# Second block, layer norm and branch gates: the variance sum moves to the Vector engine, part of the weight splitting moves to GpSimd, and the ACT, DVE and PE orders are rearranged

A Trainium2 kernel in raw Bass, reviewed for correctness before it was run.

## The reference

~~~python
import jax, jax.numpy as jnp
from jax import lax
import numpy as np
D_MODEL = 1024
BATCH = 1
SEQ = 512
DEPTH = 2
N_HEADS = 16
HEAD_DIM = D_MODEL // N_HEADS
D_FF = -(-8 * D_MODEL // (3 * 256)) * 256
N_A_LAYERS = DEPTH // 2
N_B_LAYERS = DEPTH - N_A_LAYERS
BLOCK = 128
ROPE_THETA = 10000.0
NORM_EPS = 1e-6
DILATED_BRANCHES = ((128, 1), (512, 4), (2048, 16))
def _rmsnorm(h, g):
    hf = h.astype(jnp.float32)
    y = hf * lax.rsqrt(jnp.mean(hf * hf, axis=-1, keepdims=True) + NORM_EPS)
    return (y * g.astype(jnp.float32)).astype(h.dtype)
def _rope(a):
    s, d = a.shape[1], a.shape[3]
    inv_freq = ROPE_THETA ** (-jnp.arange(0, d, 2, dtype=jnp.float32) / d)
    ang = jnp.arange(s, dtype=jnp.float32)[:, None] * inv_freq[None, :]
    cos = jnp.cos(ang)[:, None, :]
    sin = jnp.sin(ang)[:, None, :]
    af = a.astype(jnp.float32)
    a1, a2 = af[..., : d // 2], af[..., d // 2:]
    return jnp.concatenate([a1 * cos - a2 * sin, a2 * cos + a1 * sin], axis=-1).astype(a.dtype)
def _swiglu(h, w_gate, w_up, w_down):
    return (jax.nn.silu(h @ w_gate) * (h @ w_up)) @ w_down
def _stick_breaking(q, k, v):
    b, s, h, d = q.shape
    nq = s // BLOCK
    scale = d ** -0.5
    kh = k.transpose(0, 2, 1, 3)
    vh = v.transpose(0, 2, 1, 3)
    qblk = q.reshape(b, nq, BLOCK, h, d).transpose(1, 0, 3, 2, 4)
    key_pos = jnp.arange(s)
    def one_block(args):
        qb, bi = args
        qpos = bi * BLOCK + jnp.arange(BLOCK)
        strict = key_pos[None, :] < qpos[:, None]
        z = jnp.einsum('bhqd,bhkd->bhqk', qb, kh).astype(jnp.float32) * scale
        log_stay = jnp.where(strict, jax.nn.log_sigmoid(-z), 0.0)
        log_after = lax.cumsum(log_stay, axis=3, reverse=True) - log_stay
        w = jnp.where(strict, jnp.exp(jax.nn.log_sigmoid(z) + log_after), 0.0)
        return jnp.einsum('bhqk,bhkd->bhqd', w, vh.astype(jnp.float32)).astype(q.dtype)
    out = lax.map(one_block, (qblk, jnp.arange(nq)))
    return out.transpose(1, 0, 3, 2, 4).reshape(b, s, h, d)
def _to_blocks(a, r):
    b, s, h, d = a.shape
    n = s // r
    nb = -(-n // BLOCK)
    a = a.reshape(b, n, r, h, d).transpose(0, 2, 3, 1, 4)
    a = jnp.pad(a, ((0, 0), (0, 0), (0, 0), (0, nb * BLOCK - n), (0, 0)))
    return a.reshape(b, r, h, nb, BLOCK, d)
def _from_blocks(a, s):
    b, r, h, nb, blk, e = a.shape
    n = s // r
    a = a.reshape(b, r, h, nb * blk, e)[:, :, :, :n]
    return a.transpose(0, 3, 1, 2, 4).reshape(b, s, h, e)
def _dilated_branch(qb, kb, vb, steps):
    nb = qb.shape[3]
    scale = qb.shape[-1] ** -0.5
    k_prev = jnp.concatenate([jnp.zeros_like(kb[:, :, :, :1]), kb[:, :, :, :-1]], axis=3)
    v_prev = jnp.concatenate([jnp.zeros_like(vb[:, :, :, :1]), vb[:, :, :, :-1]], axis=3)
    k_band = jnp.concatenate([k_prev, kb], axis=4)
    v_band = jnp.concatenate([v_prev, vb], axis=4)
    z = jnp.einsum('brhnqd,brhnkd->brhnqk', qb, k_band).astype(jnp.float32) * scale
    qi = jnp.arange(BLOCK)[:, None]
    kj = jnp.arange(2 * BLOCK)[None, :]
    dist = BLOCK + qi - kj
    key_idx = (jnp.arange(nb)[:, None, None] - 1) * BLOCK + kj[None]
    valid = (dist >= 0)[None] & (dist <= steps)[None] & (key_idx >= 0)
    z = jnp.where(valid, z, -jnp.inf)
    m = jnp.max(z, axis=-1, keepdims=True)
    p = jnp.exp(z - m)
    den = jnp.sum(p, axis=-1, keepdims=True)
    o = jnp.einsum('brhnqk,brhnkd->brhnqd', p, v_band.astype(jnp.float32)) / den
    lse = m + jnp.log(den)
    return o, lse
def _dilated_attention(q, kv_blocks):
    s = q.shape[1]
    outs, lses = [], []
    for (window, r), (kb, vb) in zip(DILATED_BRANCHES, kv_blocks):
        o, lse = _dilated_branch(_to_blocks(q, r), kb, vb, window // r)
        outs.append(_from_blocks(o, s))
        lses.append(_from_blocks(lse, s))
    wts = jax.nn.softmax(jnp.stack(lses, axis=0), axis=0)
    return jnp.sum(wts * jnp.stack(outs, axis=0), axis=0).astype(q.dtype)
def first_inputs(seed: int = 0) -> dict:
    key = jax.random.key(seed)
    ks = jax.random.split(key, 14)
    d, f = D_MODEL, D_FF
    nrm = lambda k, shape, fan: jax.random.normal(k, shape, jnp.float32) * fan ** -0.5
    gain = lambda k, shape: 1.0 + 0.02 * jax.random.normal(k, shape, jnp.float32)
    return {
        "x": jax.random.normal(ks[0], (BATCH, SEQ, d), jnp.float32),
        "norm_mix": gain(ks[1], (DEPTH, d)),
        "w_qkv_a": nrm(ks[2], (N_A_LAYERS, d, 3 * d), d),
        "w_o_a": nrm(ks[3], (N_A_LAYERS, d, d), d),
        "norm_kv": gain(ks[4], (d,)),
        "w_kv": nrm(ks[5], (d, 2 * d), d),
        "w_q_b": nrm(ks[6], (N_B_LAYERS, d, d), d),
        "w_o_b": nrm(ks[7], (N_B_LAYERS, d, d), d),
        "norm_ffn": gain(ks[8], (DEPTH, d)),
        "w_gate": nrm(ks[9], (DEPTH, d, f), d),
        "w_up": nrm(ks[10], (DEPTH, d, f), d),
        "w_down": nrm(ks[11], (DEPTH, f, d), f),
        "norm_final": gain(ks[12], (d,)),
    }
def first_block(x, norm_mix, w_qkv_a, w_o_a, norm_kv, w_kv, w_q_b, w_o_b,
              norm_ffn, w_gate, w_up, w_down, norm_final):
    b, s, d = x.shape
    h = x
    kv_blocks = None
    for layer in range(DEPTH):
        hn = _rmsnorm(h, norm_mix[layer])
        if layer < N_A_LAYERS:
            q, k, v = jnp.split(hn @ w_qkv_a[layer], 3, axis=-1)
            q = q.reshape(b, s, N_HEADS, HEAD_DIM)
            k = k.reshape(b, s, N_HEADS, HEAD_DIM)
            v = v.reshape(b, s, N_HEADS, HEAD_DIM)
            o = _stick_breaking(q, k, v).reshape(b, s, d)
            h = h + o @ w_o_a[layer]
        else:
            j = layer - N_A_LAYERS
            if layer == N_A_LAYERS:
                kv = _rmsnorm(h, norm_kv) @ w_kv
                ks_, vs_ = jnp.split(kv, 2, axis=-1)
                ks_ = _rope(ks_.reshape(b, s, N_HEADS, HEAD_DIM))
                vs_ = vs_.reshape(b, s, N_HEADS, HEAD_DIM)
                kv_blocks = tuple((_to_blocks(ks_, r), _to_blocks(vs_, r))
                                  for (_, r) in DILATED_BRANCHES)
            q = _rope((hn @ w_q_b[j]).reshape(b, s, N_HEADS, HEAD_DIM))
            o = _dilated_attention(q, kv_blocks).reshape(b, s, d)
            h = h + o @ w_o_b[j]
        h = h + _swiglu(_rmsnorm(h, norm_ffn[layer]), w_gate[layer], w_up[layer], w_down[layer])
    return _rmsnorm(h, norm_final)
DEPTH_2 = 1
CHUNK = 64
D_SHORT = D_MODEL
D_CONF = D_MODEL
SHORT_K = 3
CONF_K = 31
D_FF_2 = -(-8 * D_MODEL // (3 * 256)) * 256
N_MOD = 6
EPS = 1e-6
LN_EPS = 1e-5
SPLITS = (D_SHORT, 2 * D_SHORT, 3 * D_SHORT,
          3 * D_SHORT + D_CONF, 3 * D_SHORT + 2 * D_CONF,
          3 * D_SHORT + 2 * D_CONF + D_MODEL)
D_IN = 3 * D_SHORT + 2 * D_CONF + 2 * D_MODEL
def rms_norm(x, g):
    xf = x.astype(jnp.float32)
    y = xf * lax.rsqrt(jnp.mean(xf * xf, axis=-1, keepdims=True) + EPS)
    return (y * g.astype(jnp.float32)).astype(x.dtype)
def layer_norm(x, g, b):
    xf = x.astype(jnp.float32)
    mu = jnp.mean(xf, axis=-1, keepdims=True)
    var = jnp.mean(jnp.square(xf - mu), axis=-1, keepdims=True)
    y = (xf - mu) * lax.rsqrt(var + LN_EPS)
    return (y * g.astype(jnp.float32) + b.astype(jnp.float32)).astype(x.dtype)
def causal_dwconv(u, w):
    k, ch = w.shape
    return lax.conv_general_dilated(
        u, w.astype(u.dtype)[:, None, :], window_strides=(1,), padding=[(k - 1, 0)],
        dimension_numbers=('NWC', 'WIO', 'NWC'), feature_group_count=ch)
def second_inputs(seed: int = 0) -> dict:
    key = jax.random.key(seed)
    ks = jax.random.split(key, 20)
    n = jax.random.normal
    d = D_MODEL
    return {
        'x': n(ks[0], (BATCH, SEQ, d), jnp.float32),
        'c': n(ks[1], (BATCH, d), jnp.float32),
        'w_ada': n(ks[2], (DEPTH_2, d, N_MOD * d), jnp.float32) * (0.5 * d ** -0.5),
        'b_ada': n(ks[3], (DEPTH_2, N_MOD * d), jnp.float32) * 0.02,
        'norm_mix_g': 1.0 + 0.05 * n(ks[4], (DEPTH_2, d), jnp.float32),
        'w_in': n(ks[5], (DEPTH_2, d, D_IN), jnp.float32) * d ** -0.5,
        'conv_short_w': n(ks[6], (DEPTH_2, SHORT_K, D_SHORT), jnp.float32) * SHORT_K ** -0.5,
        'w_short_out': n(ks[7], (DEPTH_2, D_SHORT, d), jnp.float32) * D_SHORT ** -0.5,
        'conv_conf_w': n(ks[8], (DEPTH_2, CONF_K, D_CONF), jnp.float32) * CONF_K ** -0.5,
        'conv_conf_b': n(ks[9], (DEPTH_2, D_CONF), jnp.float32) * 0.02,
        'conf_ln_g': 1.0 + 0.05 * n(ks[10], (DEPTH_2, D_CONF), jnp.float32),
        'conf_ln_b': n(ks[11], (DEPTH_2, D_CONF), jnp.float32) * 0.02,
        'w_conf_out': n(ks[12], (DEPTH_2, D_CONF, d), jnp.float32) * D_CONF ** -0.5,
        'w_o': n(ks[13], (DEPTH_2, d, d), jnp.float32) * d ** -0.5,
        'norm_ffn_g': 1.0 + 0.05 * n(ks[14], (DEPTH_2, d), jnp.float32),
        'w_ffn_in': n(ks[15], (DEPTH_2, d, 2 * D_FF_2), jnp.float32) * d ** -0.5,
        'w_ffn_out': n(ks[16], (DEPTH_2, D_FF_2, d), jnp.float32) * D_FF_2 ** -0.5,
        'final_norm_g': 1.0 + 0.05 * n(ks[17], (d,), jnp.float32),
    }
def second_block(x, c, w_ada, b_ada, norm_mix_g, w_in, conv_short_w, w_short_out,
              conv_conf_w, conv_conf_b, conf_ln_g, conf_ln_b, w_conf_out, w_o,
              norm_ffn_g, w_ffn_in, w_ffn_out, final_norm_g):
    for l in range(DEPTH_2):
        mod = jax.nn.silu(c) @ w_ada[l] + b_ada[l]
        sh1, sc1, g1, sh2, sc2, g2 = jnp.split(mod[:, None, :], N_MOD, axis=-1)
        h = rms_norm(x, norm_mix_g[l]) * (1.0 + sc1) + sh1
        proj = jnp.einsum('bsd,de->bse', h, w_in[l])
        b_s, c_s, v_s, v_c, gl_c, gate_br = jnp.split(proj, SPLITS[:-1], axis=-1)
        y_a = b_s * causal_dwconv(c_s * v_s, conv_short_w[l])
        y_a = jnp.einsum('bsc,cd->bsd', y_a, w_short_out[l])
        u = v_c * jax.nn.sigmoid(gl_c)
        u = causal_dwconv(u, conv_conf_w[l]) + conv_conf_b[l]
        u = jax.nn.silu(layer_norm(u, conf_ln_g[l], conf_ln_b[l]))
        y_b = jnp.einsum('bsc,cd->bsd', u, w_conf_out[l])
        g_a, g_b = jnp.split(jax.nn.sigmoid(gate_br), 2, axis=-1)
        mix = jnp.einsum('bsd,de->bse', g_a * y_a + g_b * y_b, w_o[l])
        x = x + g1 * mix
        h2 = rms_norm(x, norm_ffn_g[l]) * (1.0 + sc2) + sh2
        a, bgate = jnp.split(jnp.einsum('bsd,df->bsf', h2, w_ffn_in[l]), 2, axis=-1)
        x = x + g2 * jnp.einsum('bsf,fd->bsd', jax.nn.silu(a) * bgate, w_ffn_out[l])
    return rms_norm(x, final_norm_g)
def setup_inputs(seed=0):
    out = dict(first_inputs(seed))
    for name, value in second_inputs(seed + 1).items():
        if name != "x":
            out[name + "_2"] = value
    return out
def reference(
    x, norm_mix, w_qkv_a, w_o_a, norm_kv, w_kv, w_q_b, w_o_b, norm_ffn, w_gate, w_up, w_down,
    norm_final, c_2, w_ada_2, b_ada_2, norm_mix_g_2, w_in_2, conv_short_w_2, w_short_out_2,
    conv_conf_w_2, conv_conf_b_2, conf_ln_g_2, conf_ln_b_2, w_conf_out_2, w_o_2, norm_ffn_g_2,
    w_ffn_in_2, w_ffn_out_2, final_norm_g_2,
):
    x = first_block(
        x, norm_mix, w_qkv_a, w_o_a, norm_kv, w_kv, w_q_b, w_o_b, norm_ffn, w_gate, w_up,
        w_down, norm_final,
    )
    return second_block(
        x, c_2, w_ada_2, b_ada_2, norm_mix_g_2, w_in_2, conv_short_w_2, w_short_out_2,
        conv_conf_w_2, conv_conf_b_2, conf_ln_g_2, conf_ln_b_2, w_conf_out_2, w_o_2,
        norm_ffn_g_2, w_ffn_in_2, w_ffn_out_2, final_norm_g_2,
    )
_drawn_inputs = setup_inputs
def setup_inputs(seed=0):
    import zlib
    import numpy as np
    out = dict(_drawn_inputs(seed))
    spreads = {}
    factors = {'norm_mix': 3.285,
     'norm_kv': 8.0,
     'norm_ffn': 2.92,
     'norm_final': 2.728,
     'norm_mix_g_2': 3.016,
     'conv_conf_b_2': 27.103,
     'conf_ln_g_2': 51.937,
     'conf_ln_b_2': 183.037,
     'norm_ffn_g_2': 3.701}
    for name, (base, spread) in spreads.items():
        noise = np.random.default_rng([zlib.crc32(name.encode()), seed]).standard_normal(out[name].shape)
        drawn = base * np.exp(spread * noise) if base else spread * noise
        out[name] = __import__('jax').numpy.asarray(drawn.astype(out[name].dtype))
    for name, factor in factors.items():
        out[name] = (out[name] * factor).astype(out[name].dtype)
    return out
~~~

## The kernel before

This version passed the check below.

Parts that the change does not touch are left out, as marked.

~~~python
from contextlib import ExitStack
import numpy as np
import concourse.bass as bass
from concourse import mybir
F32 = mybir.dt.float32
F32R = mybir.dt.float32r
BF16 = mybir.dt.bfloat16
ALU = mybir.AluOpType
ACT = mybir.ActivationFunctionType
P = 128
SEQ = 512
D = 1024
KD = D // P
HEADS = 16
HD = 64
PAIRS = HEADS // 2
DFF = 2816
FT = DFF // P
PARTS = (8, 8, 6)
SHORT_K = 3
CONF_K = 31
EPS = 1e-6
LN_EPS = 1e-5
BLK = 128
NB = SEQ // BLK
NEG = -1e30
U_QKV = (0, 50)
U_WO = (12, 62)
U_FFN = (16, 66, 140)
U_CONF, U_SHORT, U_GA, U_GB, U_CO, U_OUT = 100, 108, 120, 128, 132, 136
ADA_TILES = PARTS[0] + KD + PARTS[1]
assert ADA_TILES * 2 == 48
U_END = U_FFN[2] + (2 * FT + len(PARTS) * KD) // 2
OFF_Q = {0: 0, 1: 128, 2: 384, 3: 768}
TRI = 1280
BANKS = 5
TURNS = ((2, 1), (1, 3), (3, 2), (0, 0))
# ... lines 38 to 41 left out
C_ID, C_ONE, C_MASK, C_COS, C_SIN, C_COUNT = 0, 128, 256, 384, 896, 1408
C_ALL = C_COUNT + TRI
V_MIX0, V_MIX1, V_KV, V_FFN0, V_FFN1, V_FIN, V_MIX2, V_CB, V_LG, V_LB, V_FFN2, V_FIN2, V_C, V_ADA = (
    0, 8, 16, 24, 32, 40, 48, 56, 64, 72, 80, 88, 96, 104)
V_SW = V_ADA + 48
V_CW = V_SW + KD * SHORT_K
V_ALL = V_CW + KD * CONF_K
M_SH1, M_SC1, M_G1, M_SH2, M_SC2, M_G2 = 0, 8, 16, 24, 32, 40
NV_OPS = CONF_K + 2
def constants():
# ... lines 52 to 58 left out
    t[:, C_COS:C_COS + SEQ] = np.tile(np.cos(angle), (4, 1))
    t[:, C_SIN:C_SIN + SEQ] = np.tile(np.sin(angle), (4, 1)) * np.where(i % HD < HD // 2, 1.0, -1.0)
# ... lines 61 to 83 left out
def build_program(nc, x_t, const_d, vec_d, stream, ada_w, out_t):
    with ExitStack() as ctx:
        def sb(name, shape, dt=F32, stack=ctx):
            return stack.enter_context(nc.sbuf_tensor(name, shape, dt))
        def sem(name):
            return ctx.enter_context(nc.semaphore(name))
# ... lines 90 to 125 left out
        PADC = CONF_K - 1
        PADS = SHORT_K - 1
# ... lines 128 to 131 left out
        G = [ctx.enter_context(nc.psum_tensor(f"G{s}", [P, SEQ], F32)) for s in range(2)]
        Z = [ctx.enter_context(nc.psum_tensor(f"Z{s}", [P, SEQ], F32)) for s in range(BANKS)]
        O = ctx.enter_context(nc.psum_tensor("O", [P, SEQ], F32))
        M = Z[BANKS - 1]
# ... lines 136 to 195 left out
        POOL_OUT = 3
        WF = Z[3]
# ... lines 198 to 247 left out
        def _(eng):
# ... lines 249 to 259 left out
            def residual(u0, rnd, gains=None, gains2=None, fin=False, last=False):
# ... lines 261 to 281 left out
                if last:
                    pair(u0 + KD // 2 - 1)
            def inverse_root(idx, total, out, eps, between):
                eng.wait_ge(wide, idx + 1)
                eng.activation(between[:, :], total[:, :], ACT.Ln, bias=epsc[:, eps:eps + 1],
                               scale=1.0 / D).then_inc(wide_ln, 1)
                eng.wait_ge(wide_ln, idx + 1)
                eng.activation(out[:, :], between[:, :], ACT.Exp, scale=-0.5).then_inc(wide_rstd, 1)
            def attention(layer):
                base = PAIRS * layer
                def slot(i, par, gemm=True, attn=True):
# ... lines 293 to 327 left out
                    def out_hi():
                        wait_apart(eng, pv_done, gp, passed)
                        eng.activation(tile(yh, a), O[:, :], ACT.Copy).then_inc(o_hi, 1)
                    if layer == 0:
                        if attn:
# ... lines 333 to 373 left out
            def ffn(which, hid, last):
                u, f = U_FFN[which], FT * which
                for part, nt in enumerate(PARTS):
                    with eng.Fori(u, u + nt) as v:
                        n = v - u
                        split_hi(v + 1, 0)
                        if which < 2:
# ... lines 381 to 383 left out
                            wait_apart(eng, a_raw, n + f + 1, passed)
                            eng.activation(tile(hid, n), af[:, :], ACT.Copy).then_inc(a_hi, 1)
                        else:
                            eng.wait_ge(used, 2 * v + 1)
                            eng.wait_ge(evac[1], v)
                            eng.activation(sgt[:, :], G[0][:, :], ACT.Silu).then_inc(evac[0], 1)
                            split_hi(v + 1, 1)
                            wait_apart(eng, evac[1], v + 1, passed)
                            eng.activation(tile(hid, n), csb[:, :], ACT.Copy).then_inc(a_hi, 1)
                    u, f = u + nt, f + nt
                    if part < len(PARTS) - 1:
# ... lines 395 to 400 left out
            def modulated(rnd, shift, hi):
                r = KD // 2 * rnd
                for i in range(KD // 2):
# ... lines 404 to 407 left out
                    eng.wait_ge(mod_t, 2 * (r + i) + 2)
                    wait(eng, mod_lo[1], r + i)
                    eng.activation(tmp[1][:, :], Z[1][:, :], ACT.Identity,
                                   bias=modc[:, shift + n + 1:shift + n + 2]).then_inc(mod_x1, 1)
                    eng.wait_ge(mod_x1, r + i + 1)
                    eng.activation(hi[:, n + 1, :], tmp[1][:, :], ACT.Copy).then_inc(mod_hi1, 1)
            eng.wait_ge(in_vec, 16)
            eng.activation(cs[:, :], vec[:, V_C:V_C + KD], ACT.Silu).then_inc(cs_ready, 1)
# ... lines 416 to 437 left out
            with eng.Fori(U_CONF, U_CONF + KD) as u:
                split_hi(u + 1, 0)
                eng.wait_ge(used, 2 * u + 1)
                eng.wait_ge(evac[1], u)
                eng.activation(sgt[:, :], G[0][:, :], ACT.Sigmoid).then_inc(evac[0], 1)
                split_hi(u + 1, 1)
            with eng.Fori(0, KD // 2) as i:
                for par in range(2):
# ... lines 446 to 449 left out
                    split_hi(u + 1, s)
                    eng.wait_ge(used, 2 * u + s + 1)
                    up, sp_ = step(-2)
                    eng.wait_ge(evac[sp_], up + 1)
                    eng.activation(csb[:, :], G[s][:, :], ACT.Copy).then_inc(evac[s], 1)
                    for j in (1, 2):
                        u, s = step(j)
                        split_hi(u + 1, s)
                    wait_apart(eng, evac[s], u + 1, passed)
                    eng.activation(tile(yh, 2 * i + par), sq[0][:, :], ACT.Copy).then_inc(s_hi, 1)
            with eng.Fori(U_GA, U_GA + KD) as u:
                split_hi(u + 1, 0)
                eng.wait_ge(used, 2 * u + 1)
                eng.wait_ge(evac[1], u)
                eng.activation(sgt[:, :], G[0][:, :], ACT.Sigmoid).then_inc(evac[0], 1)
                split_hi(u + 1, 1)
            def split_b(n):
                split_hi(U_GB + n // 2 + 1, n % 2)
            def gate_b(n):
                u, s = U_GB + n // 2, n % 2
                eng.wait_ge(used, 2 * u + s + 1)
                eng.activation(sgb[:, n, :], G[s][:, :], ACT.Sigmoid).then_inc(evac[s], 1)
            def ln_hi(n):
                eng.wait_ge(ln_t, n + 1)
                eng.activation(acc[:, n, :], acc[:, n, :], ACT.Silu, scale=vec[:, V_LG + n:V_LG + n + 1],
                               bias=vec[:, V_LB + n:V_LB + n + 1]).then_inc(ln_s, 1)
                eng.wait_ge(ln_s, n + 1)
                eng.activation(yh[:, n, :], acc[:, n, :], ACT.Copy).then_inc(u_hi, 1)
            for n in range(4):
                if n < 2:
                    for m in range(4 * n, 4 * n + 4):
                        square(m, m % 2, 8 * Q_VAR + m, acc, centred, m + 1)
                split_b(n)
                gate_b(n)
            for n in range(KD):
                ln_hi(n)
                if n % 4 == 2:
                    split_b(4 + n // 4 * 2)
                if n % 4 == 3:
                    gate_b(4 + n // 4 * 2)
                    split_b(5 + n // 4 * 2)
                    gate_b(5 + n // 4 * 2)
            with eng.Fori(U_CO, U_CO + KD // 2) as u:
                for s in range(2):
                    n = 2 * (u - U_CO) + s
                    split_hi(u + 1, s)
                    wait_apart(eng, mix_t, n + 1, passed)
                    eng.activation(tile(xh, n), tmp[s][:, :], ACT.Copy).then_inc(mix_hi, 1)
            eng.preload_act_table_set("natural_log_exp_and_others")
            residual(U_OUT, Q_FFN2)
            inverse_root(W_FFN2, O, O, 0, rstd)
            modulated(1, M_SH2, yh)
            def last_of_second(u):
                eng.preload_act_table_set("natural_log_exp_and_others")
                residual(u, Q_OUT, last=True)
            ffn(2, xh, last_of_second)
            inverse_root(W_OUT, O, O, 0, rstd)
            eng.activation(tmp[0][:, :], rstd[:, :], ACT.Exp, scale=-0.5).then_inc(wide_out, 1)
        @block.vector
        def _(eng):
            def split_lo(u, s):
                if isinstance(u, int) and u >= U_END:
                    return
                eng.wait_ge(w_hi, 2 * u + s + 1)
                eng.tensor_tensor(wl[s][:, :, :], raw[s][:, :, :], f32(wh[s][:, :, :]), ALU.subtract).then_inc(w_lo, 1)
            def operand_lo(hi, lo, n, gain, hi_sem, lo_sem, count):
                eng.wait_ge(hi_sem, count + 1)
                eng.scalar_tensor_tensor(tile(lo, n), tile(h, n), gain, f32(tile(hi, n)), ALU.mult,
                                         ALU.subtract).then_inc(lo_sem, 1)
            def residual(u0, gate=None, x_before=None, x2_before=None, gains=None, gains2=None, last=False):
                def pair(u):
                    for s in range(2):
                        n = 2 * (u - u0) + s
                        eng.wait_ge(used, 2 * u + s + 1)
                        if gate is None:
                            eng.tensor_tensor(tile(h, n), G[s][:, :], tile(h, n), ALU.add).then_inc(evac[s], 1)
                        else:
                            eng.scalar_tensor_tensor(tile(h, n), G[s][:, :], col(modc, gate + n), tile(h, n),
                                                     ALU.mult, ALU.add).then_inc(evac[s], 1)
                        split_lo(u + 1, s)
                        if gains is not None:
# ... lines 531 to 536 left out
                if last:
                    pair(u0 + KD // 2 - 1)
            def statistic(idx, eps, between=None):
                r = idx - (idx > S_MEAN)
                eng.wait_ge(stat, idx + 1)
                eng.tensor_scalar(var4[:, :], O[:, 0:NB], 1.0 / D, eps, ALU.mult, ALU.add).then_inc(var_ready, 1)
                eng.wait_ge(root_ready, r + 1)
                eng.tensor_tensor(tmp[0][:, :].rearrange("p (b t) -> p b t", b=NB),
# ... lines 545 to 550 left out
            def attention(layer):
                base = PAIRS * layer
                def slot(i, par, gemm=True, attn=True):
# ... lines 554 to 561 left out
                    def project(j, split=True):
                        u, s = step(j)
                        eng.wait_ge(used, 2 * u + s + 1)
                        if j < 2:
                            wait(eng, qk_lo, 2 * gp)
# ... lines 567 to 618 left out
                    def out_lo():
                        eng.wait_ge(o_hi, gp)
                        eng.tensor_tensor(tile(yl, a), O[:, :], f32(tile(yh, a)), ALU.subtract).then_inc(o_lo, 1)
                    if layer == 0:
                        if attn:
# ... lines 624 to 670 left out
            def ffn(which, last):
                u, f = U_FFN[which], FT * which
                for part, nt in enumerate(PARTS):
                    def hidden(v):
                        n = v - u
                        if which < 2:
                            eng.wait_ge(used, 2 * v + 1)
                            wait(eng, silu, n + f)
                            eng.tensor_tensor(gs[:, :], G[0][:, :], rstd[:, :], ALU.mult).then_inc(evac[0], 1)
                            if not (isinstance(v, int) and v == U_FFN[which]):
                                split_lo(v + 1, 0)
                            eng.wait_ge(used, 2 * v + 2)
                            wait(eng, a_raw, n + f)
                            eng.tensor_tensor(us[:, :], G[1][:, :], rstd[:, :], ALU.mult).then_inc(evac[1], 1)
                            split_lo(v + 1, 1)
                        else:
                            split_lo(v + 1, 0)
                            eng.wait_ge(used, 2 * v + 2)
                            eng.wait_ge(evac[0], v + 1)
                            eng.wait_ge(a_lo, n + f)
                            eng.tensor_tensor(csb[:, :], G[1][:, :], sgt[:, :], ALU.mult).then_inc(evac[1], 1)
                            split_lo(v + 1, 1)
                    loop(eng, u, u + nt, hidden, peel=which < 2 and part == 0)
# ... lines 694 to 699 left out
            def modulated(rnd, gm, shift, hi, lo):
# ... lines 701 to 704 left out
                def even_lo(i):
                    n = 2 * i
                    eng.wait_ge(mod_hi0, r + i + 1)
                    eng.scalar_tensor_tensor(lo[:, n, :], Z[n % 4][:, :], modc[:, shift + n:shift + n + 1],
                                             f32(hi[:, n, :]), ALU.add, ALU.subtract).then_inc(mod_lo[0], 1)
                for i in range(KD // 2):
                    wait(eng, mod_lo[0], r + i - 1)
                    scaled(Z[2 * i % 4], 2 * i)
                    if i > 0:
# ... lines 714 to 717 left out
            chain = Z
            def taps(t, part, parts):
                for k in range(-(-CONF_K * part // parts), -(-CONF_K * (part + 1) // parts)):
                    total = chain[k % 2][:, :]
# ... lines 722 to 726 left out
                    else:
                        eng.wait_ge(tap_d, NV_OPS * t + k - 1)
                        eng.scalar_tensor_tensor(tile(acc, t) if k == CONF_K - 2 else total, window, weight, total,
                                                 ALU.mult, ALU.add).then_inc(tap_d, 1)
            def conv_end(t):
                eng.wait_ge(tap_d, NV_OPS * t + CONF_K)
                eng.scalar_tensor_tensor(tile(acc, t), chain[0][:, :], col(vec, V_CB + t), tile(acc, t), ALU.add,
                                         ALU.add).then_inc(tap_d, 1)
                eng.wait_ge(tap_d, NV_OPS * t + CONF_K + 1)
                eng.tensor_tensor(ssum[:, :], ssum[:, :], tile(acc, t), ALU.add).then_inc(tap_d, 1)
            for n in range(KD):
                if n < 2:
# ... lines 739 to 752 left out
            eng.wait_ge(ada_mm, half)
            eng.tensor_tensor(modc[:, 0:half], M[:, 0:half], vec[:, V_ADA:V_ADA + half], ALU.add).then_inc(modc_ready, 1)
            eng.wait_ge(gfe_sum, 4)
            eng.tensor_scalar(gfe[:, :], gfe[:, :], EPS, None, ALU.add).then_inc(gfe_sum, 1)
            statistic(S_MID, EPS)
            eng.wait_ge(rstd_ready, 3)
# ... lines 759 to 765 left out
            def last_of_first(u):
                eng.wait_ge(ada_mm, 2 * half)
                eng.tensor_tensor(modc[:, half:2 * half], M[:, half:2 * half], vec[:, V_ADA + half:V_ADA + 2 * half],
                                  ALU.add).then_inc(modc_ready, 1)
                eng.wait_ge(modc_ready, 2)
                for at, scale, gain in ((0, M_SC1, V_MIX2), (KD, M_SC2, V_FFN2)):
                    eng.scalar_tensor_tensor(gmc[:, at:at + KD], modc[:, scale:scale + KD], 1.0, vec[:, gain:gain + KD],
                                             ALU.add, ALU.mult).then_inc(gmc_ready, 1)
                eng.wait_ge(gmc_ready, 1)
                eng.tensor_tensor(gmc[:, 0:KD], gmc[:, 0:KD], vec[:, V_FIN:V_FIN + KD], ALU.mult).then_inc(gmc_ready, 1)
                residual(u)
            ffn(1, last_of_first)
            def output(n):
                eng.scalar_tensor_tensor(tile(h, n), tile(h, n), col(vec, V_FIN + n), WF[:, :],
                                         ALU.mult, ALU.mult).then_inc(y_ready, 1)
            eng.wait_ge(gmc_ready, 3)
            eng.wait_ge(wide_rstd, W_MIX2 + 1)
            modulated(0, 0, M_SH1, xh, xl)
            eng.wait_ge(wide_rstd, W_FIN + 1)
            eng.wait_ge(padded, 2)
            def conf(t):
                for m in range(4):
                    n = 4 * t + m
                    u = U_CONF + n
                    eng.wait_ge(used, 2 * u + 2)
                    eng.wait_ge(evac[0], u + 1)
                    eng.tensor_tensor(tile(cin[:, :, PADC:], n), G[1][:, :], sgt[:, :], ALU.mult).then_inc(evac[1], 1)
                    if m == 0:
                        eng.wait_ge(evac[1], U_CONF + t + 1)
                    taps(t, m, 4)
                    output(n)
                conv_end(t)
            loop(eng, 0, 2, conf, peel=True)
            eng.wait_ge(evac[1], U_CONF + KD)
            def short(i):
                t = i + 2
                for par in range(2):
                    n = 2 * i + par
                    def step(j):
                        g = 3 * par + j
                        return U_SHORT + 3 * i + g // 2, g % 2
                    u, s = step(0)
                    taps(t, 3 * par, 6)
                    uc, sc = u, s
                    u, s = step(1)
                    eng.wait_ge(evac[sc], uc + 1)
                    eng.wait_ge(used, 2 * u + s + 1)
                    wait(eng, s_lo, n)
                    eng.tensor_tensor(cv[:, PADS:], G[s][:, :], csb[:, :], ALU.mult).then_inc(evac[s], 1)
                    uv, sv = u, s
                    taps(t, 3 * par + 1, 6)
                    for k in range(SHORT_K):
                        weight = col(vec, SHORT_K * n + V_SW + k)
                        if k == 0:
                            eng.wait_ge(evac[sv], uv + 1)
                            eng.tensor_scalar(Z[2][:, :], cv[:, 0:SEQ], weight, None, ALU.mult).then_inc(s_tap, 1)
                        else:
                            eng.wait_ge(s_tap, SHORT_K * n + k)
                            eng.scalar_tensor_tensor((Z[2] if k == 1 else sq[1])[:, :], cv[:, k:k + SEQ], weight,
                                                     Z[2][:, :], ALU.mult, ALU.add).then_inc(s_tap, 1)
                    u, s = step(2)
                    eng.wait_ge(s_tap, SHORT_K * n + SHORT_K)
                    eng.wait_ge(used, 2 * u + s + 1)
                    eng.tensor_tensor(sq[0][:, :], G[s][:, :], sq[1][:, :], ALU.mult).then_inc(evac[s], 1)
                    taps(t, 3 * par + 2, 6)
                    eng.wait_ge(s_hi, n + 1)
                    eng.wait_ge(evac[s], u + 1)
                    eng.tensor_tensor(tile(yl, n), sq[0][:, :], f32(tile(yh, n)), ALU.subtract).then_inc(s_lo, 1)
                conv_end(t)
            loop(eng, 0, KD // 2, short, peel=True)
            with eng.Fori(0, 2) as i:
                for m in range(4):
                    t = i + 6
                    n = 4 * i + m
                    u = U_GA + n
                    if m < 3:
                        taps(t, 2 * m, 6)
                    eng.wait_ge(used, 2 * u + 2)
                    eng.wait_ge(evac[0], u + 1)
                    eng.tensor_tensor(tile(ma, n), G[1][:, :], sgt[:, :], ALU.mult).then_inc(evac[1], 1)
                    if m < 3:
                        taps(t, 2 * m + 1, 6)
                    if m == 2:
                        conv_end(t)
            eng.wait_ge(stat, S_MEAN + 1)
            eng.tensor_scalar(tmp[0][:, :], O[:, :], 1.0 / D, None, ALU.mult).then_inc(var_ready, 1)
            eng.wait_ge(var_ready, S_MEAN + 1)
            for n in range(KD):
                eng.tensor_tensor(acc[:, n, :], acc[:, n, :], tmp[0][:, :], ALU.subtract).then_inc(centred, 1)
                if n in (3, 7):
                    split_lo(U_GB + 1, n // 4)
            statistic(S_VAR, LN_EPS, between=(U_GB + 2, 0))
            eng.wait_ge(rstd_ready, 5)
            eng.wait_ge(centred, KD)
            def ln_lo(n):
                eng.wait_ge(u_hi, n + 1)
                eng.tensor_tensor(yl[:, n, :], acc[:, n, :], f32(yh[:, n, :]), ALU.subtract).then_inc(u_lo, 1)
            ahead = 2
            for n in range(KD + ahead):
                if n < KD:
                    eng.tensor_tensor(acc[:, n, :], acc[:, n, :], rstd[:, :], ALU.mult).then_inc(ln_t, 1)
                if n == 1:
                    split_lo(U_GB + 2, 1)
                if n >= ahead:
                    ln_lo(n - ahead)
                if n - ahead == 2:
                    split_lo(U_GB + 3, 0)
                if n - ahead == 3:
                    split_lo(U_GB + 3, 1)
                if n - ahead == 6:
                    split_lo(U_CO, 0)
            split_lo(U_CO, 1)
            eng.wait_ge(evac[1], U_GB)
            def mix(u):
                for s in range(2):
                    n = 2 * (u - U_CO) + s
                    wait(eng, mix_lo, n - 1)
                    eng.wait_ge(used, 2 * u + s + 1)
                    eng.tensor_tensor(tmp[s][:, :], G[s][:, :], tile(sgb, n), ALU.mult).then_inc(evac[s], 1)
                    split_lo(u + 1, s)
                    eng.wait_ge(evac[s], u + 1)
                    eng.tensor_tensor(tmp[s][:, :], tmp[s][:, :], tile(ma, n), ALU.add).then_inc(mix_t, 1)
                    eng.wait_ge(mix_hi, n + 1)
                    eng.tensor_tensor(tile(xl, n), tmp[s][:, :], f32(tile(xh, n)), ALU.subtract).then_inc(mix_lo, 1)
            loop(eng, U_CO, U_CO + KD // 2, mix, peel=True)
            eng.wait_ge(y_ready, KD)
            residual(U_OUT, gate=M_G1)
            eng.wait_ge(wide_rstd, W_FFN2 + 1)
            modulated(1, KD, M_SH2, yh, yl)
            ffn(2, lambda u: residual(u, gate=M_G2, last=True))
            eng.wait_ge(wide_rstd, W_OUT + 1)
            for n in range(POOL_OUT, KD):
                eng.scalar_tensor_tensor(h[:, n, :], h[:, n, :], vec[:, V_FIN2 + n:V_FIN2 + n + 1], O[:, :],
                                         ALU.mult, ALU.mult).then_inc(done_d, 1)
        @block.gpsimd
        def _(eng):
            def clear(count):
                eng.memset(ssum[:, :], 0.0).then_inc(ss_clear, 1)
                eng.wait_ge(ss_clear, count + 1)
            def add_square(s, count):
                eng.wait_ge(sq_ready, count + 1)
                wait(eng, sq_added, count)
                eng.tensor_tensor(ssum[:, :], ssum[:, :], sq[s][:, :], ALU.add).then_inc(sq_added, 1)
            def add_second(s, n):
                eng.wait_ge(sq2_ready, n + 1)
                eng.wait_ge(sq2_added, n + 2)
                eng.tensor_tensor(ssum2, ssum2, tmp[s][:, :], ALU.add).then_inc(sq2_added, 1)
            def add_round(rnd, second=False, but_last=False):
                with eng.Fori(0, KD // 2 - but_last) as i:
                    for s in range(2):
# ... lines 916 to 922 left out
            def clear_after(idx, rnd):
                eng.wait_ge(wide, idx + 1)
                eng.wait_ge(sq_added, 8 * rnd + KD - 1)
                eng.memset(ssum[:, :], 0.0).then_inc(sq_added, 1)
            def modulated(rnd, hi, lo):
                r = KD // 2 * rnd
                for i in range(KD // 2):
                    n = 2 * i + 1
                    eng.wait_ge(mod_hi1, r + i + 1)
                    eng.tensor_tensor(lo[:, n, :], tmp[1][:, :], f32(hi[:, n, :]), ALU.subtract).then_inc(mod_lo[1], 1)
            def inverse_root(idx, cleared):
                eng.wait_ge(var_ready, idx + 1)
                eng.tensor_tensor(root4[:, :], var4[:, :], mhalf[:, 0:1].to_broadcast([P, NB]), ALU.pow)\
                   .then_inc(root_ready, 1)
                clear(cleared)
            def attention(layer):
                base = PAIRS * layer
                def slot(i, par, gemm=True, attn=True):
                    p = 2 * i + par
                    a, gp = p - 1, p + base
                    def lo(dst_h, dst_l, j):
                        eng.wait_ge(qk_hi, 2 * gp + j + 1)
                        eng.tensor_tensor(dst_l[:, :], qkv[j][:, :], f32(dst_h[:, :]),
                                          ALU.subtract).then_inc(qk_lo, 1)
                    def swap(j):
                        g = 3 * par + j
                        u, s = U_QKV[layer] + 3 * i + g // 2, g % 2
                        wait_apart(eng, evac[s], u + 1, passed)
                        for row in range(0, P, HD // 2):
                            other = row ^ (HD // 2)
                            eng.dma_start(qkv[j][row:row + HD // 2, :], tmp[j][other:other + HD // 2, :],
                                          accum_op=ALU.add).then_inc(swapped, 16)
                    if layer == 0:
                        if gemm:
# ... lines 957 to 970 left out
            def fold_ada(j, s):
# ... lines 972 to 975 left out
                for m, half in enumerate((4, 2)):
                    eng.wait_ge(ada_fold, 3 * j + m + 1)
                    eng.tensor_tensor(aprod[:, 0:half, :], aprod[:, 0:half, :], aprod[:, half:2 * half, :],
                                      ALU.add).then_inc(ada_fold, 1)
                eng.wait_ge(ada_fold, 3 * j + 3)
                wait(eng, ada_mm, j - 1)
                eng.tensor_tensor(asum[s][:, :], aprod[:, 0, :], aprod[:, 1, :], ALU.add).then_inc(ada_sum, 1)
            def ffn(which, hid_h, hid_l, rnd):
                f = FT * which
# ... lines 985 to 1014 left out
                add_round(rnd, second=which == 1, but_last=which > 0)
            def split_lo(u, s):
                eng.wait_ge(w_hi, 2 * u + s + 1)
                eng.wait_ge(w_lo, 2 * u + s)
                eng.tensor_tensor(wl[s][:, :, :], raw[s][:, :, :], f32(wh[s][:, :, :]), ALU.subtract).then_inc(w_lo, 1)
            eng.memset(mhalf[:, :], -0.5).then_inc(ss_clear, 1)
            eng.memset(phalf[:, :], 0.5).then_inc(gfe_sum, 1)
            eng.memset(epsc[:, 0:1], EPS).then_inc(gfe_sum, 1)
            eng.memset(epsc[:, 1:2], EPS * EPS).then_inc(gfe_sum, 1)
            clear(1)
            for n in range(KD):
                add_square(n % 2, n)
            inverse_root(S_IN, 2)
            attention(0)
            add_round(Q_FFN0)
            inverse_root(S_FFN0, 3)
            eng.wait_ge(cs_ready, 1)
            ffn(0, yh, yl, Q_MID)
            inverse_root(S_MID, 4)
            attention(1)
            add_round(Q_FFN1)
            eng.memset(ssum2, 0.0).then_inc(sq2_added, 2)
            inverse_root(S_FFN1, 5)
            eng.wait_ge(gfe_sum, 5)
            eng.tensor_tensor(gfe[:, :], gfe[:, :], phalf[:, 0:1].to_broadcast([P, KD]), ALU.pow).then_inc(gfe_ready, 1)
            ffn(1, yh, yl, Q_FIN)
            clear_after(W_FIN, Q_FIN)
            eng.memset(cin[:, :, 0:PADC], 0.0).then_inc(padded, 1)
            eng.memset(cv[:, 0:PADS], 0.0).then_inc(padded, 1)
            modulated(0, xh, xl)
            with eng.Fori(U_CONF + 1, U_GB + 1) as u:
                for s in range(2):
                    split_lo(u, s)
            eng.wait_ge(var_ready, S_MEAN + 1)
            clear(6)
            add_round(Q_VAR)
            inverse_root(S_VAR, 7)
            add_round(Q_FFN2, but_last=True)
            clear_after(W_FFN2, Q_FFN2)
            modulated(1, yh, yl)
            ffn(2, xh, xl, Q_OUT)
            for n in range(POOL_OUT):
                eng.wait_ge(hg_ready, n + 1)
                eng.wait_ge(wide_out, 1)
                eng.tensor_tensor(h[:, n, :], acc[:, n, :], tmp[0][:, :], ALU.mult).then_inc(done_p, 1)
        @block.tensor
        def _(eng):
            def product(u, s, src_h, src_l, ready, before, kt=KD, ks=None):
                for k in (range(kt) if ks is None else ks):
                    if k == 0:
                        eng.wait_ge(w_lo, 2 * u + s + 1)
                        wait(eng, evac[s], u)
                    if ready is mod_lo:
                        eng.wait_ge(ready[k % 2], before // 2 + k // 2 + 1)
                    else:
                        eng.wait_ge(ready, before + k + 1)
                    eng.matmul(G[s][:, :], wh[s][:, k, :], src_h[:, k, :], start=k == 0, stop=False)
                    eng.matmul(G[s][:, :], wh[s][:, k, :], src_l[:, k, :], start=False, stop=False)
                    mm = eng.matmul(G[s][:, :], wl[s][:, k, :], src_h[:, k, :], start=False, stop=k == kt - 1)
                    if k == kt - 1:
                        mm.then_inc(used, 1)
            def steps(u0, pairs, src_h, src_l, ready, before, kt=KD):
                with eng.Fori(u0, u0 + pairs) as u:
                    for s in range(2):
                        product(u, s, src_h, src_l, ready, before, kt)
            def both(u, src_h, src_l, ready, before):
                for k in range(KD):
                    for s in range(2):
                        product(u, s, src_h, src_l, ready, before, ks=[k])
            def statistic(ready, count, total=ssum, at=0):
                eng.wait_ge(ready, count)
                for b in range(NB):
# ... lines 1087 to 1095 left out
            def spread_root(idx):
                eng.wait_ge(diag_ready, idx - (idx > S_MEAN) + 1)
                eng.matmul(O[:, :], ones, tmp[0][:, :], start=True, stop=True).then_inc(spread, 1)
            def attention(layer):
                base = PAIRS * layer
# ... lines 1101 to 1229 left out
            def ffn(which, src_h, src_l, hid_h, hid_l, x_before, stat_idx=None, count=None, ready=x_lo):
                u, f = U_FFN[which], FT * which
                for part, nt in enumerate(PARTS):
# ... lines 1233 to 1260 left out
                    u, f = u + KD // 2, f + nt
            def output(layer):
                for s in range(2):
                    product(U_WO[layer], s, yh, yl, o_lo, PAIRS * layer, ks=[KD - 1])
                steps(U_WO[layer] + 1, 3, yh, yl, o_lo, PAIRS * layer)
            attention(0)
            output(0)
            ffn(0, xh, xl, yh, yl, KD, S_FFN0, KD * (Q_FFN0 + 1))
            attention(1)
            output(1)
            ffn(1, xh, xl, yh, yl, 3 * KD, S_FFN1, KD * (Q_FFN1 + 1))
            mix2 = (O, sq2_added, KD + 1, ssum2, tmp[1], sq2_ready, KD)
            fin = (WF, sq_added, KD * Q_FIN + KD - 1, ssum[:, :], sq[1], sq_ready, KD * (Q_FIN + 1))
            wide_sum(*mix2, finish=False)
            wide_sum(*fin, finish=False)
            wide_sum(*mix2, start=False)
            wide_sum(*fin, start=False)
            both(U_CONF, xh, xl, mod_lo, 0)
            steps(U_CONF + 1, 7 + 12, xh, xl, mod_lo, 0)
            with eng.Fori(U_GA, U_GA + KD - 1) as u:
                product(u, 0, xh, xl, mod_lo, 0)
                product(u, 1, yh, yl, s_lo, 0)
            u = U_GA + KD - 1
            product(u, 0, xh, xl, mod_lo, 0)
            product(u, 1, yh, yl, s_lo, 0, ks=range(0, 4))
            eng.wait_ge(tap_d, NV_OPS * KD)
            eng.matmul(O[:, :], ones, ssum[:, :], start=True, stop=True).then_inc(stat, 1)
            product(u, 1, yh, yl, s_lo, 0, ks=range(4, KD))
            steps(U_GB, 1, xh, xl, mod_lo, 0)
            u = U_GB + 1
            product(u, 0, xh, xl, mod_lo, 0)
            product(u, 1, xh, xl, mod_lo, 0, ks=range(0, 2))
            statistic(sq_added, KD * (Q_VAR + 1))
            product(u, 1, xh, xl, mod_lo, 0, ks=range(2, KD))
            spread_root(S_VAR)
            steps(u + 1, 2, xh, xl, mod_lo, 0)
            both(U_CO, yh, yl, u_lo, 0)
            steps(U_CO + 1, 3, yh, yl, u_lo, 0)
            steps(U_OUT, 4, xh, xl, mix_lo, 0)
            wide_sum(O, sq_added, KD * Q_FFN2 + KD - 1, ssum[:, :], sq[1], sq_ready, KD * (Q_FFN2 + 1))
            ffn(2, yh, yl, xh, xl, KD, ready=mod_lo)
            wide_sum(O, sq_added, KD * Q_OUT + KD - 1, ssum[:, :], sq[1], sq_ready, KD * (Q_OUT + 1))
def tiles(w):
    k, n = w.shape
    return w.reshape(k // P, P, n // P, P).transpose(2, 1, 0, 3)
def ffn_tiles(gate, up, down):
    g, u, at = tiles(gate), tiles(up), 0
    out = []
    for nt in PARTS:
        out.append(np.stack([g[at:at + nt], u[at:at + nt]], 1).reshape(2 * nt, P, KD, P))
        d = np.zeros((KD, P, KD, P), down.dtype)
        d[:, :, 0:nt] = tiles(down[at * P:(at + nt) * P])
        out.append(d)
        at += nt
    return out
def columns(v):
    return v.reshape(-1, P).T
def kernel(**inp):
    import concourse.bacc as bacc
    from concourse.bass_utils import run_bass_kernel_spmd
# ... lines 1321 to 1350 left out
    args = [nc.dram_tensor(k, list(v.shape), F32, kind="ExternalInput").ap() for k, v in arrays.items()]
    args.append(nc.dram_tensor("out_t", [P, KD, SEQ], F32, kind="ExternalOutput").ap())
# ... lines 1353 to 1356 left out
~~~

## The change

The change shortens the serial stretch around the layer norm of the conformer branch. The Vector engine adds the squared deviations itself, through `Z[0]` and then into `ssum`, while it is still centring. GpSimd takes over the low-part weight splits of `U_GB + 1` and `U_GB + 2`. The final-norm scaling of `h` leaves the convolution loop and fills a later gap, and the tensor engine's statistic and spread matmuls are placed at new points between products.

~~~diff
--- before.py
+++ after.py
@@ -474,22 +474,34 @@
                 eng.activation(acc[:, n, :], acc[:, n, :], ACT.Silu, scale=vec[:, V_LG + n:V_LG + n + 1],
                                bias=vec[:, V_LB + n:V_LB + n + 1]).then_inc(ln_s, 1)
                 eng.wait_ge(ln_s, n + 1)
                 eng.activation(yh[:, n, :], acc[:, n, :], ACT.Copy).then_inc(u_hi, 1)
-            for n in range(4):
-                if n < 2:
-                    for m in range(4 * n, 4 * n + 4):
-                        square(m, m % 2, 8 * Q_VAR + m, acc, centred, m + 1)
+            def deviation(m):
+                square(m, m % 2, 8 * Q_VAR + m, acc, centred, m + 1)
+            for m in range(6):
+                deviation(m)
+            split_b(0)
+            gate_b(0)
+            for m in range(6, KD):
+                deviation(m)
+            split_b(1)
+            gate_b(1)
+            ln_hi(0)
+            ln_hi(1)
+            split_b(2)
+            ln_hi(2)
+            ln_hi(3)
+            gate_b(2)
+            split_b(3)
+            gate_b(3)
+            for n in range(4, 7):
+                ln_hi(n)
+            split_b(4)
+            ln_hi(7)
+            gate_b(4)
+            for n in range(5, KD):
                 split_b(n)
                 gate_b(n)
-            for n in range(KD):
-                ln_hi(n)
-                if n % 4 == 2:
-                    split_b(4 + n // 4 * 2)
-                if n % 4 == 3:
-                    gate_b(4 + n // 4 * 2)
-                    split_b(5 + n // 4 * 2)
-                    gate_b(5 + n // 4 * 2)
             with eng.Fori(U_CO, U_CO + KD // 2) as u:
                 for s in range(2):
                     n = 2 * (u - U_CO) + s
                     split_hi(u + 1, s)
@@ -792,9 +804,8 @@
                     eng.tensor_tensor(tile(cin[:, :, PADC:], n), G[1][:, :], sgt[:, :], ALU.mult).then_inc(evac[1], 1)
                     if m == 0:
                         eng.wait_ge(evac[1], U_CONF + t + 1)
                     taps(t, m, 4)
-                    output(n)
                 conv_end(t)
             loop(eng, 0, 2, conf, peel=True)
             eng.wait_ge(evac[1], U_CONF + KD)
             def short(i):
@@ -832,30 +843,44 @@
                     eng.wait_ge(evac[s], u + 1)
                     eng.tensor_tensor(tile(yl, n), sq[0][:, :], f32(tile(yh, n)), ALU.subtract).then_inc(s_lo, 1)
                 conv_end(t)
             loop(eng, 0, KD // 2, short, peel=True)
-            with eng.Fori(0, 2) as i:
-                for m in range(4):
-                    t = i + 6
-                    n = 4 * i + m
-                    u = U_GA + n
-                    if m < 3:
-                        taps(t, 2 * m, 6)
-                    eng.wait_ge(used, 2 * u + 2)
-                    eng.wait_ge(evac[0], u + 1)
-                    eng.tensor_tensor(tile(ma, n), G[1][:, :], sgt[:, :], ALU.mult).then_inc(evac[1], 1)
-                    if m < 3:
-                        taps(t, 2 * m + 1, 6)
-                    if m == 2:
-                        conv_end(t)
+            def gate_a(n):
+                u = U_GA + n
+                eng.wait_ge(used, 2 * u + 2)
+                eng.wait_ge(evac[0], u + 1)
+                eng.tensor_tensor(tile(ma, n), G[1][:, :], sgt[:, :], ALU.mult).then_inc(evac[1], 1)
+            for t in (6, 7):
+                for m in range(3):
+                    taps(t, 2 * m, 6)
+                    gate_a(4 * (t - 6) + m)
+                    taps(t, 2 * m + 1, 6)
+                conv_end(t)
+                if t == 6:
+                    gate_a(3)
+            def centre(n):
+                eng.tensor_tensor(acc[:, n, :], acc[:, n, :], tmp[0][:, :], ALU.subtract).then_inc(centred, 1)
+            def add_deviation(n):
+                eng.wait_ge(sq_ready, KD * Q_VAR + n + 1)
+                if n == 1:
+                    eng.tensor_tensor(Z[0][:, :], sq[0][:, :], sq[1][:, :], ALU.add).then_inc(sq_added, 2)
+                else:
+                    eng.wait_ge(sq_added, KD * Q_VAR + n)
+                    eng.tensor_tensor((Z[0] if n < KD - 1 else ssum)[:, :], Z[0][:, :], sq[n % 2][:, :],
+                                      ALU.add).then_inc(sq_added, 1)
             eng.wait_ge(stat, S_MEAN + 1)
             eng.tensor_scalar(tmp[0][:, :], O[:, :], 1.0 / D, None, ALU.mult).then_inc(var_ready, 1)
             eng.wait_ge(var_ready, S_MEAN + 1)
-            for n in range(KD):
-                eng.tensor_tensor(acc[:, n, :], acc[:, n, :], tmp[0][:, :], ALU.subtract).then_inc(centred, 1)
-                if n in (3, 7):
-                    split_lo(U_GB + 1, n // 4)
-            statistic(S_VAR, LN_EPS, between=(U_GB + 2, 0))
+            for n in range(3):
+                centre(n)
+            gate_a(KD - 1)
+            for n in range(3, KD):
+                centre(n)
+                if n < KD - 1:
+                    add_deviation(n - 2)
+            for n in range(KD - 3, KD):
+                add_deviation(n)
+            statistic(S_VAR, LN_EPS)
             eng.wait_ge(rstd_ready, 5)
             eng.wait_ge(centred, KD)
             def ln_lo(n):
                 eng.wait_ge(u_hi, n + 1)
@@ -863,18 +888,17 @@
             ahead = 2
             for n in range(KD + ahead):
                 if n < KD:
                     eng.tensor_tensor(acc[:, n, :], acc[:, n, :], rstd[:, :], ALU.mult).then_inc(ln_t, 1)
-                if n == 1:
-                    split_lo(U_GB + 2, 1)
                 if n >= ahead:
                     ln_lo(n - ahead)
-                if n - ahead == 2:
-                    split_lo(U_GB + 3, 0)
-                if n - ahead == 3:
-                    split_lo(U_GB + 3, 1)
-                if n - ahead == 6:
-                    split_lo(U_CO, 0)
+            split_lo(U_GB + 3, 0)
+            for n in range(KD // 2):
+                output(n)
+            split_lo(U_GB + 3, 1)
+            for n in range(KD // 2, KD):
+                output(n)
+            split_lo(U_CO, 0)
             split_lo(U_CO, 1)
             eng.wait_ge(evac[1], U_GB)
             def mix(u):
                 for s in range(2):
@@ -1044,12 +1068,13 @@
             modulated(0, xh, xl)
             with eng.Fori(U_CONF + 1, U_GB + 1) as u:
                 for s in range(2):
                     split_lo(u, s)
-            eng.wait_ge(var_ready, S_MEAN + 1)
-            clear(6)
-            add_round(Q_VAR)
-            inverse_root(S_VAR, 7)
+            split_lo(U_GB + 1, 0)
+            inverse_root(S_VAR, 6)
+            split_lo(U_GB + 1, 1)
+            for s in range(2):
+                split_lo(U_GB + 2, s)
             add_round(Q_FFN2, but_last=True)
             clear_after(W_FFN2, Q_FFN2)
             modulated(1, yh, yl)
             ffn(2, xh, xl, Q_OUT)
@@ -1281,19 +1306,21 @@
                 product(u, 0, xh, xl, mod_lo, 0)
                 product(u, 1, yh, yl, s_lo, 0)
             u = U_GA + KD - 1
             product(u, 0, xh, xl, mod_lo, 0)
-            product(u, 1, yh, yl, s_lo, 0, ks=range(0, 4))
+            product(u, 1, yh, yl, s_lo, 0, ks=range(0, 2))
             eng.wait_ge(tap_d, NV_OPS * KD)
             eng.matmul(O[:, :], ones, ssum[:, :], start=True, stop=True).then_inc(stat, 1)
-            product(u, 1, yh, yl, s_lo, 0, ks=range(4, KD))
-            steps(U_GB, 1, xh, xl, mod_lo, 0)
+            product(u, 1, yh, yl, s_lo, 0, ks=range(2, KD))
+            product(U_GB, 0, xh, xl, mod_lo, 0)
+            product(U_GB, 1, xh, xl, mod_lo, 0, ks=range(0, 5))
+            statistic(sq_added, KD * (Q_VAR + 1))
+            product(U_GB, 1, xh, xl, mod_lo, 0, ks=range(5, KD))
             u = U_GB + 1
-            product(u, 0, xh, xl, mod_lo, 0)
-            product(u, 1, xh, xl, mod_lo, 0, ks=range(0, 2))
-            statistic(sq_added, KD * (Q_VAR + 1))
-            product(u, 1, xh, xl, mod_lo, 0, ks=range(2, KD))
+            product(u, 0, xh, xl, mod_lo, 0, ks=range(0, 2))
             spread_root(S_VAR)
+            product(u, 0, xh, xl, mod_lo, 0, ks=range(2, KD))
+            product(u, 1, xh, xl, mod_lo, 0)
             steps(u + 1, 2, xh, xl, mod_lo, 0)
             both(U_CO, yh, yl, u_lo, 0)
             steps(U_CO + 1, 3, yh, yl, u_lo, 0)
             steps(U_OUT, 4, xh, xl, mix_lo, 0)
~~~

## The check

The check is the build for the chip, then a run in the instruction-level simulator with its race detector on. The run must end, and the outputs must be finite and agree with the reference within bounds. The ways it can end:

A. it passes
B. a data race: two accesses to the same memory (SBUF, PSUM or DRAM) that nothing orders, a PSUM bank conflict among them
C. a semaphore race: a wait that different increments can meet, or an increment or clear that is not ordered with a wait and can change what the wait sees
D. deadlock or hang: instructions wait on each other for ever, whether the build finds the cycle, the simulator stops, or the run times out
E. NaN or inf turns up in an output or on the way
F. wrong values: finite, but they differ from the reference by more than the check allows
G. a read of memory that was never written or still holds another tile's data, or an access out of bounds
H. the build refuses the kernel: no space, an operand or instruction that the hardware rules do not allow, or a check of the builder such as low-precision accumulation
I. the chip stops the program with an error

## The review, before the run

**Variance sum.** `add_deviation(1)` adds 2 to `sq_added` and n = 2..7 add 1 each, so the round still adds 8. PE's `statistic(sq_added, KD * (Q_VAR + 1))` is met only by the n = 7 add, which writes `ssum`. Each add from n = 2 waits `sq_added >= KD * Q_VAR + n`, which covers the read-after-write on `Z[0]`. ACT overwrites `sq[0]` for m = 2 only after the +2, assuming the hidden `square` waits for index minus one as its earlier use suggests. GpSimd resumes at `add_round(Q_FFN2)`, whose wait on `sq_added` orders it behind DVE.

**`ssum`, `Z[0]`, `O`.** The mean matmul reads `ssum`. DVE waits `stat` before it reaches the n = 7 add. `Z[0]` was last the tap chain on the same engine, finished before PE's `tap_d` wait. GpSimd's clear in `inverse_root(S_VAR, 6)` follows `var_ready`, hence PE's read. `ss_clear` stands at 6 before it, and the wait for 7 is right.

**Gates.** `gate_a` runs 0..2, 3, 4..6, 7, in order. Product (127,1) needs `evac[1] >= 127`, which `gate_a(6)` gives before the last taps. `gate_a(7)` needs that product, which resumes after the mean matmul. Product (128,1) then needs 128. No cycle.

**Deadlock walk.**
- ACT does deviations 0..5, split and gate 0, then deviations 6 and 7.
- DVE's last add needs only product (128,0) beyond that.
- PE's statistic sits inside product (128,1), and ACT asks for that product only afterwards.
- `spread_root` needs `root_ready`, which needs GpSimd's split (129,0). That needs `split_b(0)`, already done.
- `split_b(4)` needs product (130,0), fed by GpSimd.

All of it proceeds.

**`output(n)`.** `WF` is `Z[3]`, and nothing shown writes it between the old place and the new one. `h` is next changed after `wait_ge(y_ready, KD)`. Safe.

**`w_lo`, the least trusted place.** This one semaphore is raised by GpSimd and by DVE. GpSimd's `split_lo` orders itself with `eng.wait_ge(w_lo, 2 * u + s)`; DVE's version waits only for `w_hi`. With U_GB = 128, GpSimd now makes value 261 for (130,0) and 262 for (130,1). DVE then makes 263 with `split_lo(U_GB + 3, 0)`.

What DVE knows at that point:
- `u_hi >= 8`, and `w_hi` for (131,0) from `split_b(4)`.
- `split_b(4)` reuses `wh[0]`, so it follows product (130,0), which waited for `w_lo >= 261`.
- `root_ready` proves only that GpSimd passed (129,0).

Nothing visible shows that GpSimd finished (130,1). That split needs `split_b(3)` and 261, and then runs beside product (130,0), ACT's `ln_hi` work and DVE.

PE's wait for product (130,1) is `w_lo >= 262`. DVE's increment for (131,0) could meet it while `wl[1]` still holds older weights. In expected timing GpSimd is well ahead, so values would be correct, but no dependency enforces it.

The old version closed this handover. ACT's squares before `split_b(0)` waited on `sq_added` raised by GpSimd after all its splits. Moving those adds to DVE removed that edge. Elsewhere odd and even work on two engines gets separate semaphores (`mod_lo[0]`, `mod_lo[1]`).

The hidden weight-load code could restore the order if it waits for both slots before loading `raw[0]`. With one raw buffer per `s`, a wait per slot is likelier.

**Other checks.** Shapes, dtypes, at most one PSUM input per DVE op, `rstd_ready` 5 and the reuse of `yh`/`yl` after product (127,1) hold. The arithmetic is the same sum up to grouping.

A 31%, B 5%, C 54%, D 4%, E 1%, F 2%, G 1%, H 1%, I 1%

Forecast: C.

## The result

The version failed with a semaphore race.

~~~text
SemaphoreRace: DVE (I-5129) increments semaphore 113:w_lo from 262 to 263 and is not ordered after SP (I-11590)'s wait for it >= 262, which can be met by Pool (I-6493) (incremented it to 262) and also by this update: on hardware the wait may pass after either.
~~~

## The repair

A later version passed the same check. Against the failing version:

~~~diff
--- before.py
+++ after.py
@@ -885,18 +885,19 @@
             def ln_lo(n):
                 eng.wait_ge(u_hi, n + 1)
                 eng.tensor_tensor(yl[:, n, :], acc[:, n, :], f32(yh[:, n, :]), ALU.subtract).then_inc(u_lo, 1)
             ahead = 2
             for n in range(KD + ahead):
                 if n < KD:
                     eng.tensor_tensor(acc[:, n, :], acc[:, n, :], rstd[:, :], ALU.mult).then_inc(ln_t, 1)
                 if n >= ahead:
                     ln_lo(n - ahead)
+            eng.wait_ge(w_lo, 2 * (U_GB + 3))
             split_lo(U_GB + 3, 0)
             for n in range(KD // 2):
                 output(n)
             split_lo(U_GB + 3, 1)
             for n in range(KD // 2, KD):
                 output(n)
             split_lo(U_CO, 0)
             split_lo(U_CO, 1)
             eng.wait_ge(evac[1], U_GB)
~~~

## Why

**What the numbers mean.** `w_lo` counts finished low-part splits in weight order. `split_lo(u, s)` raises it to `2 * u + s + 1`, and readers wait for that count. The code has U_GB = 128. GpSimd's new lines `for s in range(2):` / `split_lo(U_GB + 2, s)` make 261 for (130,0) and 262 for (130,1). DVE's `split_lo(U_GB + 3, 0)` then makes 263 for (131,0). The last two are the updates in the message: Pool to 262, DVE from 262 to 263.

**The missing order.** GpSimd's `split_lo` begins with `eng.wait_ge(w_hi, 2 * u + s + 1)` and `eng.wait_ge(w_lo, 2 * u + s)`, so it takes its turn in the count. DVE's `split_lo` has only the `w_hi` wait. Before DVE reaches (131,0), the shown code tells it this much:
- `statistic(S_VAR, LN_EPS)` waits for `root_ready`, which GpSimd raises between its splits (129,0) and (129,1).
- `ln_lo(7)` waits for `u_hi >= 8`. That puts DVE behind `gate_b(3)` on ACT, hence behind product (129,1), which needed `w_lo >= 260`.
- `w_hi` for (131,0) comes from `split_b(4)`. If that split waits before reusing `wh[0]`, it follows product (130,0), which needed 261. The helper is left out.

None of these covers GpSimd's (130,1). With `w_lo` at 261, DVE's update may therefore come first and itself make 262. A reader waiting for 262 then passes while (130,1) is unfinished.

**The waiter.** The message names SP's wait for 262. SP's code is left out. The value fits a wait before `raw[1]` is loaded again, but that is inference. PE's wait for product (130,1) has the same value and the same exposure in the shown code; the message does not name it.

**What the simulator saw.** DVE's update went from 262 to 263, so in that run GpSimd came first. The objection is to the lack of enforced order. No wrong value was reported.

**Why the old version passed.** Its handover was at (129,0). `split_b(0)` followed squares 0 to 3 on ACT. GpSimd added those squares with `add_round(Q_VAR)`, after its split loop. As long as `square` waits for earlier adds before reusing `sq`, `w_hi` for (129,0) implied that GpSimd's splits were done. The change gave the adds to DVE and moved the handover to (131,0), so that chain no longer stands there.

**The repair.** It is one line, `eng.wait_ge(w_lo, 2 * (U_GB + 3))`, which waits for 262 before DVE's (131,0). DVE adds nothing between its earlier splits and this point, so 262 cannot be reached without GpSimd's (130,1). SP may still wake after 263, but that now implies (130,1) is done. This is a real ordering and not a way to quiet the check. DVE's later splits follow in its own program order and need no such wait.

The repaired version passed with the rest of the change intact. The regrouped variance sum, the moved `output(n)`, the gates and the PE placements therefore did not have to be changed for the check to pass.

**Not settled.** The evidence does not show exactly what SP's wait protects, or whether the checker would also have reported PE's wait.

## On a chip

It could do harm: if DVE's increment overtook GpSimd's, PE could multiply with older weights in `wl[1]`, and SP could load over `raw[1]` while GpSimd still reads it, if that is what its hidden wait guards. This rests on the code, on the tool's words "on hardware the wait may pass after either", and on the Trainium skill's architecture overview, by which engines run in parallel and synchronize only through semaphores. The simulated run had GpSimd first, and nothing shown says how often a chip would order it otherwise.

## The review in hindsight

The review was right in letter and place. The deciding step was to list what DVE knows at `split_lo(U_GB + 3, 0)` and find that "Nothing visible shows that GpSimd finished (130,1)". Its counts, 262 for GpSimd's last split and 263 for DVE, are those of the message. It also found the cause in the change: the old edge ran through the `sq_added` adds that left GpSimd.

One detail differs. The review named PE's wait for `w_lo >= 262`, while the tool named SP's wait for the same value. SP's code is left out, so that reader could not be seen. The review kept open that hidden weight-load code might wait for both slots and restore the order; the result shows that it does not do so in a way that covers this update.

## What to carry to other kernels

When two engines raise one counting semaphore in turn, check at each handover that the second engine waits for the first engine's last count, directly or through a chain of other waits, before adding its own. A wait on the input data, such as `w_hi` here, does not by itself give that order. When work moves from one engine to another, look for handovers that were safe only through the moved work's semaphores. One wait for the expected count before the second engine's first increment was enough here.
